# A change to a kernel

A Trainium2 kernel in Tile. Each change is traced through the code before it is run; then its result is given, and at the end why.

## The inputs

From the reference program:

~~~python
D_MODEL = 1024
BATCH = 1
SEQ = 256
DEPTH = 2
HEAD_DIM = 64
BLOCK = 128
ROPE_THETA = 10000.0
EPS = 1e-6
A_HEADS = 8
IDX_HEADS = 4
IDX_DIM = 64
TOPK_MAX = 256
B_Q_HEADS = 8
B_KV_HEADS = 2
WINDOW = 128
C_HEADS = 8
A_WIDTH = A_HEADS * HEAD_DIM
B_WIDTH = B_Q_HEADS * HEAD_DIM
B_KV_WIDTH = B_KV_HEADS * HEAD_DIM
C_WIDTH = C_HEADS * HEAD_DIM
SPLIT_SIZES = (
    A_WIDTH, A_WIDTH, A_WIDTH, A_WIDTH,
    IDX_HEADS * IDX_DIM, IDX_DIM, IDX_HEADS,
    B_WIDTH, B_KV_WIDTH, B_KV_WIDTH, B_WIDTH,
    C_WIDTH, C_WIDTH, C_WIDTH, C_WIDTH,
    D_MODEL, D_MODEL, D_MODEL,
)
D_IN = int(sum(SPLIT_SIZES))
SPLIT_OFFSETS = [int(o) for o in np.cumsum(SPLIT_SIZES)[:-1]]
CTX_LEN = 256
GRID_W = 64
N_MIXERS = 4
GROUP_W = D_MODEL // N_MIXERS
D_MIX = GROUP_W * N_MIXERS
HG_DK = 64
HG_DV = 64
HG_HEADS = GROUP_W // HG_DV
HG_CHUNK = 64
GA_HEADS = GROUP_W // HEAD_DIM
GA_KV = GA_HEADS // 2
DF_V = 64
DF_QK = DF_V // 2
DF_HEADS = GROUP_W // DF_V
WN_KV = WN_HEADS // 2
def setup_inputs(seed=0):
    out = dict(first_inputs(seed))
    for name, value in second_inputs(seed + 1).items():
        if name != "x":
            out[name + "_2"] = value
    return out
def setup_inputs(seed=0):
    import zlib
    import numpy as np
    out = dict(_drawn_inputs(seed))
    spreads = {}
    factors = {'norm_g': 8.0,
     'b_ada': 7.13,
     'sinks': 8.0,
     'w_br_a': 3.265,
     'w_br_b': 3.764,
     'final_g': 2.832,
     'ctx_2': 4.631,
     'b_ada_2': 8.0,
     'hg_lb_logits_2': 8.0,
     'hg_norm_g_2': 45.002,
     'ga_q_norm_g_2': 8.0,
     'ga_k_norm_g_2': 22.012,
     'df_lambda_2': 8.0,
     'df_subln_g_2': 64.0,
     'wn_sink_2': 64.0}
    for name, (base, spread) in spreads.items():
        noise = np.random.default_rng([zlib.crc32(name.encode()), seed]).standard_normal(out[name].shape)
        drawn = base * np.exp(spread * noise) if base else spread * noise
        out[name] = __import__('jax').numpy.asarray(drawn.astype(out[name].dtype))
    for name, factor in factors.items():
        out[name] = (out[name] * factor).astype(out[name].dtype)
    return out
~~~

## The kernel

This version passes the check below. Parts that the changes do not touch are left out, as marked.

~~~python
import math
from collections import deque
from contextlib import ExitStack
import concourse.bass as bass
import concourse.tile as tile
from concourse import mybir
F32 = mybir.dt.float32
F32R = mybir.dt.float32r
BF = mybir.dt.bfloat16
U8 = mybir.dt.uint8
AF = mybir.ActivationFunctionType
OP = mybir.AluOpType
# ... lines 13 to 20 left out
OFF1 = dict(aq=0, ak=512, av=1024, ag=1536, idx=2048, bq=2372, bkv=2884, bg=3140,
# ... lines 22 to 25 left out
def _flat(t):
    n = len(t.shape)
    ax = "abcd"[:n - 1]
    return t.rearrange("p " + " ".join(ax) + " -> p (" + " ".join(ax) + ")")
_CF = (("cfill", (128,)), ("ctri", (128,)), ("cs64", (2, 2, 64)),
       ("cs32", (2, 2, 32)), ("dmask", (4,)))
# ... lines 32 to 37 stand in the diff
    def __getitem__(self, i):
        _, k = i[:2]
        if isinstance(k, int):
            return self.ts[k // 4][(i[0], k % 4) + tuple(i[2:])]
        h = k.start // 4
        return self.ts[h][(i[0], slice(k.start - 4 * h, k.stop - 4 * h)) + tuple(i[2:])]
    def parts(self):
        return [(t, slice(4 * h, 4 * h + 4)) for h, t in enumerate(self.ts)]
# ... lines 46 to 52 stand in the diff
        pool = lambda name, bufs, **k: ctx.enter_context(tc.tile_pool(name=name, bufs=bufs, **k))
        self.const = pool("const", 1)
        self.keep = pool("keep", 1)
        self.wr = pool("wr", 3)
        self.wh = pool("wh", 4)
        self.wl = pool("wl", 4)
        self.wk = pool("wk", 2)
        self.dram = pool("dram", 1, space=bass.MemoryType.DRAM)
        ps = bass.MemoryType.PSUM
        self.pj = pool("pj", 3, space=ps)
        self.lg = pool("lg", 2, space=ps)
        self.tr = pool("tr", 2, space=ps)
        self.py = pool("py", 1, space=ps)
        self.bg = deque()
        self.due = self.rate = 0.0
        self.spare = None
        self.nspare = 0
    def K(self, name, shape, dt=F32, tag=None):
        return self.keep.tile(shape, dt, name=name, tag=tag or name)
    def W(self, name, shape, dt=F32, tag=None):
        tag = tag or name
# ... lines 74 to 81 stand in the diff
        self.nc.tensor.matmul(o, l, r, start=start, stop=stop, skip_group_check=True)
    def T(self, o, i):
        n = i.shape[0]
        self.nc.tensor.transpose(o, i, self.ident[:n, :n])
    def split(self, h, l, x, eng="s"):
        if eng == "s":
            self.nc.scalar.activation(h, x, AF.Copy)
# ... lines 89 to 91 left out
    def load_consts(self):
        nc, I, C = self.nc, self.I, self.const
        cols = C.tile([128, _COLS], F32, name="cols")
        nc.sync.dma_start(out=cols, in_=I["cols"])
        self.colB, self.colA = cols[:, 24:120], cols[:, 120:188]
        self.sel4 = C.tile([128, 128], F32, name="sel4")
        self.ones = C.tile([128, 128], F32, name="ones")
        self.mhalf = C.tile([128, 8], F32, name="mhalf")
        self.cs = C.tile([128, 8, 32], F32, name="cs")
        nc.vector.memset(self.cs, 0.0)
        th = self.W("cth", [128, 24], tag="af")
        nc.scalar.activation(th, cols[:, :24], AF.Tanh, scale=0.5)
        for j in range(3):
            o = 8 * j
            nc.vector.scalar_tensor_tensor(self.cs[:, :, j], th[:, o:o + 8], 1.0, cols[:, o:o + 8],
# ... lines 107 to 116 left out
    def more_consts(self):
        nc, I, C, V = self.nc, self.I, self.const, self.nc.vector
# ... lines 119 to 124 left out
        for t, o, n in ((rows, 0, 280), (dfl, 280, 256)):
            src = I["rows"][o:o + n]
            nc.sync.dma_start(out=t, in_=bass.AP(tensor=src.tensor, offset=src.offset, ap=[[0, 128], [1, n]]))
        self.sink1, self.sink2, self.gq, self.gk = rows[:, :16], rows[:, 16:24], rows[:, 24:152], rows[:, 152:280]
        o = 0
        for name, shape in _CF:
# ... lines 131 to 137 left out
        for name, shape, dt in _CB:
# ... lines 139 to 149 left out
        self.nsink2 = C.tile([128, 8], F32, name="nsink2")
# ... lines 151 to 155 left out
        V.tensor_reduce(sm, pr, axis=AX.X, op=OP.add)
# ... lines 157 to 180 left out
        V.tensor_tensor(self.fA, self.fB, lbs, op=OP.add)
    def raw(self, ap, k0, c0, n, spare=False):
# ... lines 183 to 190 left out
    def wtile(self, ap, c0, n=256, kt=8, pre=None):
        hs, ls = [], []
        for k in range(0, kt, 4):
            r = pre[k // 4] if pre else self.raw(ap, k, c0, n)
            h = self.wh.tile([128, 4, 256], F32R, name="wh", tag="wh")
            l = self.wl.tile([128, 4, 256], F32R, name="wl", tag="wl")
            self.split(h[:, :, :n], l[:, :, :n], r[:, :, :n])
            hs.append(h)
            ls.append(l)
        return tuple(lambda k, c=slice(0, n), t=t: t[k // 4][:, k % 4, c] for t in (hs, ls))
# ... lines 201 to 205 left out
    def fill(self, n, tags):
        keep, self.spare = self.spare, tags
        for _ in range(min(n, len(self.bg))):
            self.bg.popleft()()
        self.spare = keep
    def proj_tok(self, w, n, u):
        p = self.P(self.pj, [128, 2, 256])
        for t in range(2):
            ts = slice(t * 128, t * 128 + 128)
            for k in range(8):
                for i, (a, b) in enumerate(((0, 0), (1, 0), (0, 1))):
                    self.mm(p[:, t, :n], u[a][:, k, ts], w[b](k), start=k == 0 and i == 0,
                            stop=k == 7 and i == 2)
        return p
    def proj_ch(self, w, u, kt=8):
        p = self.P(self.pj, [128, 2, 256])
        for j in range(2):
            cs = slice(j * 128, j * 128 + 128)
            for k in range(kt):
                for i, (a, b) in enumerate(((0, 0), (1, 0), (0, 1))):
                    self.mm(p[:, j, :], w[b](k, cs), u[a][:, k, :], start=k == 0 and i == 0,
                            stop=k == kt - 1 and i == 2)
        return p
    def ada(self, l, blk):
# ... lines 230 to 233 left out
        mod = self.const.tile([128, 24, nv], F32, name=f"mod{blk}{l}")
        def load(n):
            return [self.raw(wa, k, n * 256, 256, True) for k in (0, 4)]
        def job(n, ws=None):
            ws = ws or load(n)
            bias = self.colB[:, 48 * (blk - 1) + 24 * l:48 * (blk - 1) + 24 * l + 24]
            p = self.P(self.pj, [128, 512])
# ... lines 241 to 247 stand in the diff
                self.T(pc[:, j].rearrange("p g v -> p (g v)"), sb[:, 128 * j:128 * j + 128])
            r = self.W("adar", [128, 2, nv])
            nc.vector.tensor_reduce(r, pc[:, :, :, v0:v0 + nv].rearrange("p j g v -> p j v g"), axis=AX.X, op=OP.add)
            nc.vector.scalar_tensor_tensor(mod[:, 2 * n:2 * n + 2, :], r, 0.5,
                                           bias[:, 2 * n:2 * n + 2][:, :, None].to_broadcast([128, 2, nv]),
                                           op0=OP.mult, op1=OP.add)
        return mod, [lambda ws=None, n=n: job(n, ws) for n in range(12)], load
    def chan_sum(self, x, square=False):
        p = self.P(self.lg, [128, 512])
        for k in range(8):
            if square and k % 2 == 0:
                q = self.W("th", [128, 2, 256])
# ... lines 260 to 262 left out
        sb = self.W("cs", [128, 256])
        self.nc.scalar.activation(sb, p[:, :256], AF.Copy)
        return sb
    def mean_row(self, x):
        sb = self.chan_sum(x)
        p = self.P(self.lg, [128, 512])
        self.mm(p[:, :256], self.sel4, sb)
        return p[:, :256]
    def rstd_row(self, x, eps):
        V = self.nc.vector
        sb = self.chan_sum(x, True)
        p = self.P(self.lg, [128, 512])
        for t in range(2):
            self.mm(p[:, 256 + t:257 + t], sb[:, 128 * t:128 * t + 128], self.sel4[:, 0:1])
        c = self.W("rc", [128, 2])
# ... lines 278 to 293 left out
    def rope(self, dst, src, H, cs, D=64, axial=False, dup=False):
        V = self.nc.vector
        n = H * D
        src = src[:, :, :n]
# ... lines 298 to 322 left out
    def tok_to_ch(self, dst, src, scale=1.0, n=2):
# ... lines 324 to 328 left out
    def probs(self, hs, L, logits, nm, ss, nsink=None):
        nc = self.nc
        nh = len(hs)
        p = self.P(self.lg, [128, nh, L])
# ... lines 333 to 335 left out
        nc.vector.tensor_reduce(nmx, p, axis=AX.X, op=OP.max, negate=True)
        if nsink is not None:
            nc.vector.tensor_tensor(nmx, nmx, nsink[:, sl], op=OP.min)
        e = self.W("pe", [128, nh, L])
        for j, h in enumerate(hs):
            nc.scalar.activation(e[:, j, :], p[:, j, :], AF.Exp, bias=nm[:, h:h + 1], accum_out=ss[:, h:h + 1])
        return e
    def p_times_v(self, e, hs, L, y, v):
        nst = L // 128
        p = self.P(self.tr, [128, 4, 128])
        ef = e.rearrange("p h (s c) -> p (h s) c", c=128)
        nb = ef.shape[1]
        for b in range(nb):
            self.T(p[:, b, :], ef[:, b, :])
        pt = self.W("pt", [128, 4, 128])
        self.nc.scalar.activation(pt[:, :nb], p[:, :nb], AF.Copy)
        for j, h in enumerate(hs):
            for s in range(nst):
                self.mm(y[:, h, :], pt[:, j * nst + s, :], v(h, s), start=s == 0, stop=s == nst - 1)
    def softmax_scale(self, nm, ss, H, sink=None):
        nc = self.nc
        if sink is not None:
            es = self.W("es", [128, 8])[:, :H]
            nc.vector.tensor_tensor(es, nm, sink, op=OP.add)
            nc.scalar.activation(es, es, AF.Exp)
            nc.vector.tensor_tensor(ss, ss, es, op=OP.add)
# ... lines 362 to 371 stand in the diff
        nc = self.nc
        th = self.W("th", [128, 2, 256])
        nc.scalar.activation(th, p, AF.Tanh, scale=0.5)
        nc.vector.scalar_tensor_tensor(dst, th, 1.0, p, op0=OP.add, op1=OP.mult)
    def affine_split(self, h, l, x, scale, bias, r=None):
        V = self.nc.vector
        for k in range(8):
            t = self.W("af", [128, 256])
            if r is None:
# ... lines 381 to 385 left out
    def block1(self, l, xT, mod, pre):
        nc, V, A = self.nc, self.nc.vector, self.nc.scalar
        wi = self.I["w_in"][l]
        r = self.rstd_row(xT, EPS)
        g1 = self.W("g1", [128, 8])
        for n in range(0, 8, 2):
            V.scalar_tensor_tensor(g1[:, n:n + 2], mod[:, 8 + n:10 + n, 0], 1.0,
                                   self.colA[:, 8 + 8 * l + n:10 + 8 * l + n], op0=OP.add, op1=OP.mult)
        u = self.pair("u", ("uh", "ul"))
        self.affine_split(u[0], u[1], xT, g1, mod[:, 0:8, 0], r)
        if l == 1:
            self.fill(4, ["a4", "a5", "a6", "g1", "g2", "g3", "t3a", "t3b"])
        def tiles(nm, n):
            for i in range(n):
                yield i, self.wtile(wi, OFF1[nm] + 256 * i)
                self.after_tile()
        f2 = lambda t: t.rearrange("p t h d -> p t (h d)")
        iqT = self.K("iqT", [128, 3, 256], tag="s3")
        iws = self.K("iws", [128, 2, 4])
        w = self.wtile(wi, OFF1["idx"], pre=pre.get("idx"))
        ro = self.W("ro", [128, 2, 4, 64])
# ... lines 407 to 410 left out
        def qk_a(w, dst, sc):
            ro = self.W("ro", [128, 2, 4, 64])
# ... lines 413 to 418 left out
        ro = self.W("ro", [128, 2, 4, 64])
# ... lines 420 to 424 left out
        for t in range(2):
            L = 128 * (t + 1)
            S = self.W("score", [128, 256])[:, :L]
# ... lines 428 to 457 left out
        def gate(m):
            for i, w in tiles(m + "g", 2):
                self.gate_silu(gT[m][:, 2 * i:2 * i + 2], self.proj_ch(w, u))
# ... lines 461 to 475 left out
        for i, w in tiles("bq", 2):
            ro = self.W("ro", [128, 2, 4, 64])
            self.rope(ro, self.proj_tok(w, 256, u), 4, self.cs1)
            self.tok_to_ch(bqT[:, 2 * i:2 * i + 2], f2(ro), 0.125)
        for i, w in tiles("bkv", 1):
            p = self.proj_tok(w, 256, u)
            A.activation(bv, p[:, :, 128:256], AF.Copy)
            ro = self.W("ro", [128, 2, 4, 64])
            self.rope(ro.rearrange("p t (h a) d -> p t h a d", a=2), p, 2, self.cs1, dup=True)
            self.tok_to_ch(bkT, f2(ro))
        ysB = self.causal_softmax(8, ("n1", "t2"), bqT, lambda h: bkT[64 * (h % 2):64 * (h % 2) + 64, h // 4],
# ... lines 487 to 489 left out
                                  sink=self.sink1[:, 8 * l:8 * l + 8], nsink=self.nsink1[:, 8 * l:8 * l + 8])
# ... lines 491 to 493 left out
        for mi, m in enumerate("acb"):
# ... lines 495 to 499 left out
            for n in range(4):
                cs = slice(2 * n, 2 * n + 2)
# ... lines 502 to 510 left out
        g4 = self.W("g4", [128, 8])
# ... lines 512 to 526 left out
    def weights_t(self, e, hs, L, nm, ss, sink=None):
# ... lines 528 to 543 left out
        pt = self.W("pt", [128, 4, 128])
        nc.scalar.activation(pt[:, :nb], p[:, :nb], AF.Copy)
        return pt
    def causal_softmax(self, H, tags, qT, kT, v, mask, sink=None, nsink=None):
        ys = []
        for t in range(2):
            L = 128 * (t + 1)
            nh, nst = 512 // L, t + 1
            nm, ss = self.stat("nm"), self.stat("ss")
# ... lines 553 to 576 left out
    def stick(self, qT, kT, v, g, Y):
        nc, V, A = self.nc, self.nc.vector, self.nc.scalar
# ... lines 579 to 617 left out
        V = self.nc.vector
# ... lines 619 to 630 left out
    def residual(self, n, r, g, b, name):
        V = self.nc.vector
        if g is not None:
            ag = self.W("mg", [128, 8])
            V.tensor_scalar(ag, g, ALPHA, None, op0=OP.mult)
        if b is not None:
            ab = self.W("mb", [128, 8])
            V.tensor_scalar(ab, b, ALPHA, None, op0=OP.mult)
        for k in range(8):
            if r is None:
# ... lines 641 to 643 left out
            if b is not None:
# ... lines 645 to 649 left out
    def norm_layer(self, x):
        V = self.nc.vector
        s = self.mean_row(x)
        for k in range(0, 8, 2):
            V.scalar_tensor_tensor(x[:, k:k + 2], s[:, None, :].to_broadcast([128, 2, 256]), -1.0 / 1024,
                                   x[:, k:k + 2], op0=OP.mult, op1=OP.add)
        return self.rstd_row(x, LN_EPS)
    def forget(self, l, d, p, FT, KT):
        V = self.nc.vector
        th = self.W("th", [128, 2, 256])
        self.nc.scalar.activation(th, p, AF.Tanh, scale=0.5)
        for c in range(2):
            i = 2 * d + c
# ... lines 663 to 669 stand in the diff
            cmp_ = self.W("gc", [128, 2, 2, 2, 32])
            ks = self.W("kc", [128, 2, 256])
            V.tensor_tensor(ks, KT[:, 0], KT[:, 1], op=OP.add)
        def rhs(h, t0, w, b):
            a = QT[64 * (h % 2):64 * (h % 2) + 64, 0, h // 2, t0:t0 + 1]
            return _ap(QT, a, [[2 * b, w // (2 * b)], [512 + b, 2], [1, b]])
        def small(lhs, rh, first, mask):
            for a in range(2):
# ... lines 678 to 684 left out
                if first:
                    A.activation(cmp_[:, a], p, AF.Copy)
                else:
                    V.copy_predicated(cmp_[:, a].rearrange("p c t n -> p (c t) n"),
                                      mask[:, None, :].to_broadcast([128, 4, 32]),
                                      p.rearrange("p c t n -> p (c t) n"))
        def diag_view(a, base, st):
            return _ap(att, att[:, 0, a, 0, base:base + 1], [[256, 2], [st, 2], [1, 128]])
        if out:
            small(ks, lambda h, t0: QT[64 * (h % 2):64 * (h % 2) + 64, 0, h // 2, t0:t0 + 32], True, None)
            V.tensor_tensor(QT[:, 1], QT[:, 0], FT[:, 1], op=OP.mult)
            V.tensor_tensor(QT[:, 0], QT[:, 0], FT[:, 0], op=OP.mult)
        for lev in range(8):
            b = 1 << lev
            if out and b < 128:
                kc = self.W("kc", [128, 2, 256])
                A.activation(_ap(kc, kc, [[b, 2], [2 * b, 256 // b], [1, b]]),
# ... lines 702 to 730 left out
            if out:
                q = _ap(QT, QT, [[512 + b, 2], [2 * b, nb], [1, b]])
                V.tensor_tensor(q, q, _ap(FT, FT[:, 0, 0, b:b + 1], [[512 - b, 2], [2 * b, nb], [0, b]]), op=OP.mult)
            k = _ap(KT, KT, [[512 + b, 2], [2 * b, nb], [1, b]])
            V.tensor_tensor(k, k, _ap(FT, FT[:, 1, 0, b:b + 1], [[-(512 + b), 2], [2 * b, nb], [0, b]]), op=OP.mult)
            if lev < 7:
                f = _ap(FT, FT, [[2 * b, 2 * nb]])
                V.tensor_tensor(f, f, _ap(FT, FT[:, 0, 0, b:b + 1], [[2 * b, 2 * nb]]), op=OP.mult)
        ns = None
        if state:
            kt = self.K("ktok", [128, 4, 2, 128], tag="a4")
            for c in range(4):
                if c % 2 == 0:
                    p = self.P(self.tr, [128, 2, 2, 128])
                for t in range(2):
                    self.T(p[:, c % 2, t], KT[:, c // 2, c % 2, 128 * t:128 * t + 128])
                if c % 2:
                    A.activation(kt[:, c - 1:c + 1], p, AF.Copy)
            ns = self.K("S0", [128, 4, 128], tag="b2")
            V.memset(ns, 0.0)
            p = self.P(self.tr, [128, 4, 128])
            for c in range(4):
                for t in range(2):
                    self.mm(p[:, c], kt[:, c, t], v(t, c % 2), start=t == 0, stop=t == 1)
            for a in range(2):
# ... lines 756 to 762 stand in the diff
            if S0 is not None:
                for d in range(2):
                    for ct in range(2):
                        self.mm(y[:, t, 2 * ct:2 * ct + 2], QT[:, 1 - d, ct, 128 * t:128 * t + 128],
                                S0[:, 2 * d + ct], start=first, stop=False)
                        first = False
            for h in range(4):
                for s in range(2):
                    self.mm(y[:, t, h], att[:, s, h % 2, h // 2, 128 * t:128 * t + 128],
                            v(s, h // 2)[:, 64 * (h % 2):64 * (h % 2) + 64], start=first, stop=h == 3 and s == 1)
                    first = False
        y = y.rearrange("p t h d -> p (t h) d")
# ... lines 775 to 788 stand in the diff
            nm, ss = self.stat("nm"), self.stat("ss")
            pts = {}
            for hs in ([[0, 2], [1, 3]] if nh == 2 else [[h] for h in range(4)]):
                def logits(p):
                    for j, h in enumerate(hs):
                        b = 64 * (h % 2)
                        self.mm(p[:, j, :], qT[b:b + 64, h // 2, t * 128:t * 128 + 128],
                                kT[b:b + 64, h // 2, k0:k0 + L], start=j == 0, stop=masks is None)
                    if masks is not None:
                        m, st = masks[t]
                        self.mm(p[:, :, 128 * st:128 * st + 128], self.identb, m, start=False, stop=True)
                e = self.probs(hs, L, logits, nm, ss, nsink)
                pt = self.weights_t(e, hs, L, nm, ss, sink)
                for j, h in enumerate(hs):
                    pts[h] = pt[:, j * nst:j * nst + nst]
                if h % 2:
                    for c in range(h // 2 if nh == 1 else 0, h // 2 + 1):
                        for s in range(nst):
# ... lines 807 to 816 stand in the diff
        for t in range(2):
            nm, ss = self.stat("nm"), self.stat("ss")
            for h in range(4):
                qz = self.W("qz", [128, 2, 128])
                ct = h // 2
                mo = 2 * (h % 2)
                V.tensor_tensor(qz, qT[:, ct:ct + 1, t * 128:t * 128 + 128].to_broadcast([128, 2, 128]),
                                self.dmask[:, mo:mo + 2, None].to_broadcast([128, 2, 128]), op=OP.mult)
                es = []
                for ms in ([[0], [1]] if L == 512 else [[0, 1]]):
                    def logits(p):
                        for j, m in enumerate(ms):
                            self.mm(p[:, j, :], qz[:, m], kT[:, ct, k0:k0 + L])
                    e = self.probs([2 * h + m for m in ms], L, logits, nm, ss)
                    es += [e[:, j, :] for j in range(len(ms))]
                c = self.W("dc", [128, 1])
                V.reciprocal(c, ss[:, 2 * h + 1:2 * h + 2])
                V.scalar_tensor_tensor(c, ss[:, 2 * h:2 * h + 1], self.nlam[:, l:l + 1], c, op0=OP.mult, op1=OP.mult)
                V.scalar_tensor_tensor(es[0], es[1], c, es[0], op0=OP.mult, op1=OP.add)
                self.p_times_v(es[0][:, None, :], [0], L, y[:, 4 * t + h:4 * t + h + 1], lambda _, s, h=h: v(h, s))
            V.reciprocal(r[:, 4 * t:4 * t + 4], ss[:, 0:8:2])
        sq = self.sumsq(y)
        V.tensor_tensor(sq, sq, r, op=OP.mult)
# ... lines 840 to 861 stand in the diff
        for g in (self.gq, self.gk):
            t = self.W("csg", [128, 2, 2, 64])
            gl = g[:, 64 * l:64 * l + 64]
            gs = gl.rearrange("p (b a d) -> p b a d", b=2, a=2)[:, :, ::-1, :]
            for tt in range(2):
                V.tensor_tensor(t[:, tt, 0], self.cs64[:, tt, 0], gl, op=OP.mult)
                V.tensor_tensor(t[:, tt, 1].rearrange("p (b a d) -> p b a d", b=2, a=2),
                                self.cs64[:, tt, 1].rearrange("p (b a d) -> p b a d", b=2, a=2), gs, op=OP.mult)
            out.append(t)
        return out
    def block2(self, l, R, H, mod, context_done):
        nc, V, A = self.nc, self.nc.vector, self.nc.scalar
        wi = self.I["w_in_2"][l]
        st = ("c", "x")
        qs = st if l == 0 else ("x",)
        si = {"x": 0, "c": 1}
        key = {s: slice(256 * si[s], 256 * si[s] + 256) for s in st}
        k0L = {"x": (0, 512), "c": (256, 256)}
        f2 = lambda t: t.rearrange("p t h d -> p t (h d)")
# ... lines 881 to 889 stand in the diff
            self.after_tile()
        def gate(m):
            streams(self.wtile(wi, 2816 + 256 * m), qs, lambda s, w: self.gate_silu(
                G[s][:, 2 * m:2 * m + 2], self.proj_ch(w, H[s])))
        def mixer_a(ss):
            for s in ss:
                FT[s], KT[s] = (self.K(n + s, [128, 2, 2, 256], tag=tag[n + s]) for n in ("FT", "KT"))
                ai[s] = self.K("ai" + s, [128, 2, 256], tag=tag["ai" + s])
                QT[s] = self.K("QT" + s, [128, 2, 2, 256], tag=tag["QT" + s]) if s in qs else None
            for d in range(2):
                streams(self.wtile(wi, 512 + 256 * d), ss, lambda s, w: self.forget(
                    l, d, self.proj_ch(w, H[s]), FT[s], KT[s]))
            q = [s for s in ss if s in qs]
            if q:
                streams(self.wtile(wi, 0), q, lambda s, w: self.gate_silu(QT[s][:, 0], self.proj_ch(w, H[s])))
# ... lines 905 to 912 stand in the diff
            A.activation(xn, p[:, :, :n], AF.Copy)
            sq = self.W("th", [128, 2, 256])[:, :, :n]
            A.activation(sq, xn, AF.Square)
            r = self.W("rec", [128, 8])[:, :2 * H_]
            V.tensor_reduce(r, sq.rearrange("p t (h d) -> p t h d", d=64), axis=AX.X, op=OP.add)
            self.rstd_small(r, r)
            V.tensor_tensor(xn.rearrange("p t (h d) -> p t h d", d=64), xn.rearrange("p t (h d) -> p t h d", d=64),
                            r.rearrange("p (t h) -> p t h", t=2)[:, :, :, None].to_broadcast([128, 2, H_, 64]),
                            op=OP.mult)
            return xn
        def q_b(s, w):
            xn = normed(self.proj_tok(w, 256, H[s]), 4)
            ro = self.W("ro", [128, 2, 4, 64])
            if s == "x":
                self.rope(ro, xn, 4, csq, axial=True)
            else:
                V.tensor_tensor(ro, xn.rearrange("p t (h d) -> p t h d", d=64),
                                self.gq[:, None, None, 64 * l:64 * l + 64].to_broadcast([128, 2, 4, 64]), op=OP.mult)
            self.tok_to_ch(qB[:, si[s]], f2(ro), 0.125)
        def kv_b(s, w):
            p = self.proj_tok(w, 256, H[s])
            A.activation(vB[:, 2 * si[s]:2 * si[s] + 2], p[:, :, 128:], AF.Copy)
            xn = normed(p, 2)
            ro = self.W("ro", [128, 2, 4, 64])
            rk = ro.rearrange("p t (k a) d -> p t k a d", a=2)
            if s == "x":
                self.rope(rk, xn, 2, csk, axial=True, dup=True)
            else:
                for t in range(2):
                    V.tensor_tensor(rk[:, t], xn[:, t].rearrange("p (k d) -> p k d", k=2)[:, :, None]
                                    .to_broadcast([128, 2, 2, 64]),
                                    self.gk[:, None, None, 64 * l:64 * l + 64].to_broadcast([128, 2, 2, 64]), op=OP.mult)
            self.tok_to_ch(kB[:, :, key[s]], f2(ro))
# ... lines 946 to 953 stand in the diff
            if s == "x":
                self.rope(f2(ro).rearrange("p t (h d) -> p t h d", d=32), p, 8, self.cs32, D=32, axial=True)
            else:
                A.activation(f2(ro), p, AF.Copy)
            self.tok_to_ch(dst, f2(ro))
# ... lines 959 to 966 stand in the diff
            if s == "x":
                self.rope(ro, p, 4, self.cs64, axial=True)
            else:
                A.activation(f2(ro), p, AF.Copy)
            self.tok_to_ch(qD[:, si[s]], f2(ro), 0.125)
        def kv_d(s, w):
            p = self.proj_tok(w, 256, H[s])
            A.activation(vD[:, 2 * si[s]:2 * si[s] + 2], p[:, :, 128:], AF.Copy)
            ro = self.W("ro", [128, 2, 4, 64])
            rk = ro.rearrange("p t (k a) d -> p t k a d", a=2)
            if s == "x":
                self.rope(rk, p, 2, self.cs64, axial=True, dup=True)
            else:
                for t in range(2):
                    A.activation(rk[:, t], p[:, t, :128].rearrange("p (k d) -> p k d", k=2)[:, :, None]
                                 .to_broadcast([128, 2, 2, 64]), AF.Copy)
            self.tok_to_ch(kD[:, :, key[s]], f2(ro))
# ... lines 984 to 1006 stand in the diff
                w = self.wtile(self.I["w_out_2"][l], 256 * n)
                p = self.proj_ch(w, Y)
                for j in range(2):
                    k = 2 * n + j
                    V.scalar_tensor_tensor(X[:, k], p[:, j], g2[:, k, si[s]:si[s] + 1], X[:, k],
# ... lines 1012 to 1063 stand in the diff
def build(ctx, tc, I, out, dbg=None):
    N = Net(ctx, tc, I, out, dbg)
    nc = N.nc
    def flush(left=0):
        while len(N.bg) > left:
            N.bg.popleft()()
    N.load_consts()
    mod, jobs, load = N.ada(0, 1)
    N.spare = ["t3a", "t3b", "a1", "a2", "a3", "a4", "a5", "a6", "a7", "g1", "g2", "g3", "t1"]
    ws = {0: load(0)}
    N.ident = N.const.tile([128, 128], F32, name="ident")
    nc.sync.dma_start(out=N.ident, in_=I["ident"])
    ws[4] = load(4)
    xT = N.K("xT", [128, 8, 256])
    nc.sync.dma_start(out=xT, in_=I["x"])
# ... lines 1079 to 1081 left out
    pre = {"idx": [N.raw(N.I["w_in"][0], k, OFF1["idx"], 256) for k in (0, 4)]}
    t = N.K("pre", [128, 8, 256], tag="t2")
    for k in (0, 4):
        nc.sync.dma_start(out=t[:, k:k + 4], in_=N.I["w_in"][0][k * 128:k * 128 + 512, :256].rearrange(
            "(k p) n -> p k n", p=128))
    pre["aq"] = [t[:, 0:4], t[:, 4:8]]
    t = N.K("pre", [128, 8, 68], tag="n2")
    nc.sync.dma_start(out=t, in_=N.I["w_in"][0][:, OFF1["idx"] + 256:OFF1["idx"] + 324].rearrange(
        "(k p) n -> p k n", p=128))
    pre["iw"] = [t[:, 0:4], t[:, 4:8]]
    N.load_cs1()
    N.spare = ["t3a", "t3b"]
    N.bg.extend(jobs[8:])
    for l in range(2):
        nmod, jobs, _ = N.ada(1, 1) if l == 0 else N.ada(0, 2)
        N.bg.extend(jobs)
        N.rate = 0.32 if l == 0 else 0.2
        N.due = -2.0 if l == 0 else 0.0
# ... lines 1100 to 1106 stand in the diff
    def stream(l, s, x, r, g, b, mod):
        H[s] = N.pair("h" + s, {"x": ("uh", "ul"), "c": ("t1", "t2")}[s])
        sc, bi = N.mod_cols(g, b, mod, 0 if s == "x" else 1)
        N.affine_split(H[s][0], H[s][1], x, sc, bi, r)
        if s == "x" or l == 0:
            R[s] = N.residual(x, r, g, b, f"res{s}{l}")
    stream(0, "c", X, None, None, None, mod)
    stream(0, "x", xT, N.rstd_row(xT, EPS), N.colA[:, 0:8], None, mod)
    nmod, jobs, _ = N.ada(1, 2)
    N.bg.extend(jobs)
    N.rate = 0.8
    ln = lambda l: (N.colA[:, 24 + 8 * l:32 + 8 * l], N.colA[:, 40 + 8 * l:48 + 8 * l])
# ... lines 1119 to 1125 stand in the diff
    g, b = ln(1)
    for k in range(8):
        nc.vector.scalar_tensor_tensor(xT[:, k], xT[:, k], g[:, k:k + 1], r, op0=OP.mult, op1=OP.mult)
        nc.scalar.activation(xT[:, k], xT[:, k], AF.Identity, bias=b[:, k:k + 1])
        nc.sync.dma_start(out=out[:, k], in_=xT[:, k])
_INS = ["w_ada", "w_in", "w_br_a", "w_br_b", "w_br_c", "w_out", "w_in_2", "w_out_2", "w_ada_2"]
def _arrays(inputs):
# ... lines 1133 to 1135 left out
    col = lambda n: inputs[n].reshape(-1, 128).T
    twice = lambda n: np.concatenate([inputs[n].T, inputs[n].T], 0)
# ... lines 1138 to 1179 left out
def kernel(**inputs):
# ... lines 1181 to 1185 left out
    I = {n: nc.dram_tensor(n, a.shape, mybir.dt.from_np(a.dtype), kind="ExternalInput").ap()
# ... lines 1187 to 1193 left out
~~~

## The check

Each version is built for the chip and then run in the instruction-level simulator with its race detector on. The run must end, and the outputs must be finite and agree with the reference within bounds. A version can fail by a data race, a semaphore race, a deadlock, NaN or inf, wrong values, a read of memory that it has not written, or a refusal by the build. The simulator fills memory that was never written with NaN and refuses most reads of bytes that still belong to an earlier tile. Tile gives a tile its slot at its first write; tiles of one tag take their slots in the order in which the code first writes them, while other ready work may be reordered; a deadlock over slots is found when the kernel is built.

## Change 1, to the kernel above

~~~diff
--- before.py
+++ after.py
@@ -32,6 +32,7 @@
 _COLS = 188
 _CB = (("identb", (128,), BF), ("bandm", (3, 128), BF), ("gmask", (5, 32), U8), ("gmask32", (128,), U8),
        ("gmask64", (128,), U8))
+ORDER = ("aSsqkvBbpCDgFcdO", "eSKfsqkvbpcdg")
 class Halves:
     def __init__(self, ts):
         self.ts = ts
@@ -46,7 +47,7 @@
 def _parts(t):
     return t.parts() if isinstance(t, Halves) else [(t, slice(0, 8))]
 class Net:
-    BUFS = {"th": 3, "pe": 3, "ro": 2, "rt2": 1, "pt": 4, "rstd": 1, "score": 1, "adas": 1, "cs": 1, "rc": 1, "g1": 1, "g2": 1, "g4": 1}
+    BUFS = {"th": 3, "pe": 3, "ro": 2, "rt2": 1, "pt": 3, "kc": 1, "gc": 1, "rstd": 1, "score": 1, "cs": 1, "rc": 1, "g1": 1, "g2": 1, "g4": 1}
     def __init__(self, ctx, tc, I, out, dbg=None):
         self.tc, self.nc, self.I, self.out = tc, tc.nc, I, out
         self.dbg = dbg or (lambda *a: None)
@@ -74,8 +75,8 @@
         return self.wk.tile(shape, dt, name=name, tag=tag, bufs=self.BUFS.get(tag))
     def P(self, pool, shape, dt=F32):
         return pool.tile(shape, dt, name="ps")
-    def halves(self, name):
-        return Halves([self.K(name + t, [128, 4, 256], tag=t) for t in ("t3a", "t3b")])
+    def halves(self, name, tags):
+        return Halves([self.K(name, [128, 4, 256], tag=t) for t in tags])
     def pair(self, name, tags):
         return tuple(self.K(name + s, [128, 8, 256], F32R, tag=t) for s, t in zip("hl", tags))
     def mm(self, o, l, r, start=True, stop=True):
@@ -241,7 +242,7 @@
             for k in range(8):
                 g = 32 * (k % 4)
                 self.mm(p[g:g + 32, :256], self.cs[:, k, :], ws[k // 4][:, k % 4, :], start=k < 4, stop=k >= 4)
-            sb = self.W("adas", [128, 256])
+            sb = self.W("adas", [128, 256], tag="score")
             nc.scalar.activation(sb, p[:, :256], AF.Copy)
             pc = self.P(self.tr, [128, 2, 4, 32])
             for j in range(2):
@@ -362,10 +363,9 @@
         r = self.W("rec", [128, 8])[:, :H]
         nc.vector.reciprocal(r, ss)
         return r
-    def y_scale(self, y, r, H, tag=None):
-        ysb = self.K("ys", [128, H, 64], tag=tag) if tag else self.W("ysb", [128, H, 64])
-        self.nc.vector.tensor_tensor(ysb, y, r[:, :, None].to_broadcast([128, H, 64]), op=OP.mult)
-        return ysb
+    def y_scale(self, y, r, ys):
+        self.nc.vector.tensor_tensor(ys.rearrange("p (h d) -> p h d", d=64), y,
+                                     r[:, :, None].to_broadcast([128, 8, 64]), op=OP.mult)
     def stat(self, name):
         return self.W(name, [128, 8])
     def gate_silu(self, dst, p):
@@ -663,7 +663,7 @@
             V.tensor_scalar(FT[:, 1 - d, c], th[:, c], self.fB[:, l, i:i + 1], self.fA[:, l, i:i + 1],
                             op0=OP.mult, op1=OP.add)
         V.tensor_scalar(KT[:, d], FT[:, 1 - d], -0.5, 0.5, op0=OP.mult, op1=OP.add)
-    def gla(self, FT, KT, QT, out, state, S0, v, atag, ytag):
+    def gla(self, FT, KT, QT, out, state, S0, v, atag, ys):
         nc, V, A = self.nc, self.nc.vector, self.nc.scalar
         if out:
             att = self.K("att", [128, 2, 2, 2, 256], tag=atag)
@@ -756,7 +756,7 @@
                 r = slice(64 * a, 64 * a + 64)
                 A.activation(ns[r, :, r], p[r, :, r], AF.Copy)
         if not out:
-            return None, ns
+            return ns
         y = self.P(self.py, [128, 2, 4, 64])
         for t in range(2):
             first = True
@@ -775,14 +775,15 @@
         ss = self.sumsq(y)
         r = self.W("rec", [128, 8])
         self.rstd_small(r, ss)
-        return self.y_scale(y, r, 8, ytag), ns
+        self.y_scale(y, r, ys())
+        return ns
     def sumsq(self, y):
         sq = self.W("th", [128, 8, 64])
         self.nc.scalar.activation(sq, y, AF.Square)
         ss = self.W("ssq", [128, 8])
         self.nc.vector.tensor_reduce(ss, sq, axis=AX.X, op=OP.add)
         return ss
-    def gqa(self, qT, kT, k0, L, v, ytag, masks=None, sink=None, nsink=None):
+    def gqa(self, qT, kT, k0, L, v, ys, masks=None, sink=None, nsink=None):
         nh, nst = 512 // L, L // 128
         y = self.P(self.py, [128, 2, 256])
         for t in range(2):
@@ -807,10 +808,8 @@
                             for a in range(2):
                                 self.mm(y[64 * a:64 * a + 64, c, 128 * t:128 * t + 128], v(c, s),
                                         pts[2 * c + a][:, s], start=s == 0, stop=s == nst - 1)
-        ys = self.K("ys", [128, 2, 256], tag=ytag)
-        self.nc.scalar.activation(ys, y, AF.Copy)
-        return ys
-    def diff(self, l, qT, kT, k0, L, v, ytag):
+        self.nc.scalar.activation(ys().rearrange("p (c n) -> p c n", c=2), y, AF.Copy)
+    def diff(self, l, qT, kT, k0, L, v, ys):
         V = self.nc.vector
         y = self.P(self.py, [128, 8, 64])
         r = self.W("rec", [128, 8])
@@ -840,22 +839,19 @@
         V.tensor_tensor(sq, sq, r, op=OP.mult)
         self.rstd_small(sq, sq)
         V.tensor_tensor(r, r, sq, op=OP.mult)
-        return self.y_scale(y, r, 8, ytag)
-    def finish2(self, ys, g, gain=None):
+        self.y_scale(y, r, ys())
+    def finish2(self, ys, g, chan, gain):
         V = self.nc.vector
-        if len(ys.shape) == 3 and ys.shape[2] == 256:
-            V.tensor_tensor(g, ys, g, op=OP.mult)
+        if chan:
+            V.tensor_tensor(g, ys.rearrange("p (c n) -> p c n", c=2), g, op=OP.mult)
             return
         p = self.P(self.tr, [128, 2, 2, 128])
-        src = ys.rearrange("p (t h) d -> p t (h d)", t=2)
+        src = ys.rearrange("p (t n) -> p t n", t=2)
         for j in range(2):
             for t in range(2):
                 self.T(p[:, j, t], src[:, t, 128 * j:128 * j + 128])
         p = p.rearrange("p j t n -> p j (t n)")
-        if gain is None:
-            V.tensor_tensor(g, p, g, op=OP.mult)
-        else:
-            V.scalar_tensor_tensor(g, p, gain, g, op0=OP.mult, op1=OP.mult)
+        V.scalar_tensor_tensor(g, p, gain, g, op0=OP.mult, op1=OP.mult)
     def qk_gain(self, l):
         V = self.nc.vector
         out = []
@@ -881,9 +877,18 @@
         csq, csk = self.qk_gain(l)
         G, ys, FT, KT, QT, ai, S0 = {}, {}, {}, {}, {}, {}, {}
         tag = dict(FTc="a4", KTc="a5", QTc="a6", aic="n1", atc="at", FTx="a1", KTx="a2", QTx="a3", aix="b1", atx="xT",
-                   kB="g1", vB="s3", kC="g3", Ax="a1", Bx="a5", Cx="a3", Dx="a2", Ac="a6", Bc="a4", Cc="at", Dc="b1")
+                   kB="g1", vB="s3", kC="g3", qD="t3a", kD="t3b", vD="n1", Ac="a6", Ax="a1", Bc="w1", Bx="w1", Cc="at",
+                   Dc="at", Cx="a3", Dx="a3")
         if l == 1:
-            tag.update(FTc="t3a", KTc="t3b", kB="a6", vB="at", kC="a4")
+            tag.update(FTc="t3a", KTc="t3b", kB="a6", vB="at", kC="a4", qD="g3", vD="w2")
+        pairs = {}
+        def out_tile(m, s):
+            t = tag[m + s]
+            if t not in pairs:
+                pairs[t] = [self.K("ys", [128, 2, 512], tag=t), 0]
+            ys[m, s] = pairs[t][0][:, pairs[t][1]]
+            pairs[t][1] += 1
+            return ys[m, s]
         def streams(w, ss, act):
             for s in ss:
                 act(s, w)
@@ -905,8 +910,9 @@
             streams(self.wtile(wi, 256), ss, lambda s, w: A.activation(
                 ai[s], self.proj_tok(w, 256, H[s]), AF.Copy))
         def scan(s):
-            ys["A", s], S0[s] = self.gla(FT[s], KT[s], QT[s], s in qs, s == "c", S0["c"] if s == "x" else None,
-                                         lambda tt, c: ai[s][:, tt, 128 * c:128 * c + 128], tag["at" + s], tag["A" + s])
+            S0[s] = self.gla(FT[s], KT[s], QT[s], s in qs, s == "c", S0["c"] if s == "x" else None,
+                             lambda tt, c: ai[s][:, tt, 128 * c:128 * c + 128], tag["at" + s],
+                             lambda: out_tile("A", s))
         def normed(p, H_):
             n = 64 * H_
             xn = self.W("th", [128, 2, 256])[:, :, :n]
@@ -946,8 +952,8 @@
         def mixer_b(s):
             k0, L = k0L[s]
             vo = 2 * si[s]
-            ys["B", s] = self.gqa(qB[:, si[s]], kB, k0, L,
-                                  lambda c, q: vB[:, vo + q, 64 * c:64 * c + 64], tag["B" + s])
+            self.gqa(qB[:, si[s]], kB, k0, L,
+                     lambda c, q: vB[:, vo + q, 64 * c:64 * c + 64], lambda: out_tile("B", s))
         def qk_c(s, w, dst):
             p = self.proj_tok(w, 256, H[s])
             ro = self.W("ro", [128, 2, 4, 64])
@@ -959,8 +965,8 @@
         def mixer_c(s):
             k0, L = k0L[s]
             vo = 2 * si[s]
-            ys["C", s] = self.diff(l, qC[:, si[s]], kC, k0, L, lambda h, q: vC[:, vo + q, 64 * h:64 * h + 64],
-                                   tag["C" + s])
+            self.diff(l, qC[:, si[s]], kC, k0, L, lambda h, q: vC[:, vo + q, 64 * h:64 * h + 64],
+                      lambda: out_tile("C", s))
         def q_d(s, w):
             p = self.proj_tok(w, 256, H[s])
             ro = self.W("ro", [128, 2, 4, 64])
@@ -984,23 +990,23 @@
         def mixer_d(s):
             k0, L = k0L[s]
             vo = 2 * si[s]
-            ys["D", s] = self.gqa(qD[:, si[s]], kD, k0, L,
-                                  lambda c, q: vD[:, vo + q, 64 * c:64 * c + 64], tag["D" + s],
-                                  masks=[(self.bandm[:, 1], 1), (self.bandm[:, 2], 0)] if s == "x" else None,
-                                  sink=self.sink2[:, 4 * l:4 * l + 4], nsink=self.nsink2[:, 4 * l:4 * l + 4])
+            self.gqa(qD[:, si[s]], kD, k0, L,
+                     lambda c, q: vD[:, vo + q, 64 * c:64 * c + 64], lambda: out_tile("D", s),
+                     masks=[(self.bandm[:, 1], 1), (self.bandm[:, 2], 0)] if s == "x" else None,
+                     sink=self.sink2[:, 4 * l:4 * l + 4], nsink=self.nsink2[:, 4 * l:4 * l + 4])
         sub = self.W("sub", [128, 1])
         V.tensor_scalar(sub, self.colA[:, 58 + l:59 + l], 1.0 - self.lam_init[l], None, op0=OP.mult)
         gains = {"A": self.colA[:, 56 + l:57 + l], "B": None, "C": sub, "D": None}
         def finish(s):
             for i, m in enumerate("ABCD"):
-                self.finish2(ys[m, s], G[s][:, 2 * i:2 * i + 2], gains[m])
-        g2 = self.W("g2", [128, 8, 2])
-        V.tensor_scalar(g2, mod[:, 16:24], 0.5, None, op0=OP.mult)
+                self.finish2(ys[m, s], G[s][:, 2 * i:2 * i + 2], m in "BD", gains[m])
         def output(s):
+            g2 = self.W("g2", [128, 8, 2])
+            V.tensor_scalar(g2, mod[:, 16:24], 0.5, None, op0=OP.mult)
             Y = self.pair("y" + s, {"x": ("uh", "ul"), "c": ("t1", "t2")}[s])
             for k in range(0, 8, 2):
                 self.split(Y[0][:, k:k + 2], Y[1][:, k:k + 2], G[s][:, k:k + 2])
-            X = self.K("Xx", [128, 8, 256], tag="xT") if s == "x" else self.halves("X")
+            X = self.K("Xx", [128, 8, 256], tag="xT") if s == "x" else self.halves("X", ("a2", "g1"))
             for t, ks in _parts(X):
                 nc.sync.dma_start(out=t, in_=R[s][:, ks])
             for n in range(4):
@@ -1012,52 +1018,54 @@
                                            op0=OP.mult, op1=OP.add)
                 self.after_tile()
             return X, self.norm_layer(X)
-        first = [("c", "x")] if l == 0 else [("c",), ("x",)]
         qB = self.K("qB", [128, 2, 2, 256], tag="a7")
         kB = self.K("kB", [128, 2, 512], tag=tag["kB"])
         vB = self.K("vB", [128, 4, 128], tag=tag["vB"])
-        for ss in first:
-            mixer_a(ss)
+        T = {}
+        def need(n, shape, t):
+            if n not in T:
+                T[n] = self.K(n, shape, tag=t)
+            return T[n]
+        def proj_b(ss):
             q = [s for s in ss if s in qs]
             if q:
                 streams(self.wtile(wi, 1024), q, q_b)
             streams(self.wtile(wi, 1280), ss, kv_b)
-            for s in ss:
-                scan(s)
-            if ss == ("c",):
-                kC = self.K("kC", [128, 2, 512], tag=tag["kC"])
-                streams(self.wtile(wi, 1792), ss, lambda s, w: qk_c(s, w, kC[:, :, key[s]]))
-        qC = self.K("qC", [128, 2, 2, 256], tag="g2")
-        if l == 0:
-            kC = self.K("kC", [128, 2, 512], tag=tag["kC"])
-        vC = self.K("vC", [128, 4, 256], tag="n2")
-        streams(self.wtile(wi, 1536), qs, lambda s, w: qk_c(s, w, qC[:, si[s]]))
-        streams(self.wtile(wi, 1792), first[-1], lambda s, w: qk_c(s, w, kC[:, :, key[s]]))
-        streams(self.wtile(wi, 2048), st, lambda s, w: A.activation(
-            vC[:, 2 * si[s]:2 * si[s] + 2], self.proj_tok(w, 256, H[s]), AF.Copy))
-        for s in qs:
-            mixer_b(s)
-        qD = self.K("qD", [128, 2, 2, 256], tag="a7")
-        kD = self.K("kD", [128, 2, 512], tag="g1")
-        vD = self.K("vD", [128, 4, 128], tag="s3")
-        streams(self.wtile(wi, 2304), qs, q_d)
-        streams(self.wtile(wi, 2560), st, kv_d)
-        self.spare = None
-        if l == 0:
-            mixer_c("c")
-            mixer_d("c")
-        else:
-            mixer_c("x")
-            mixer_d("x")
-        for s in qs:
-            G[s] = self.K("Gx", [128, 8, 256], tag="xT") if s == "x" else self.halves("G")
-        for m in range(4):
-            gate(m)
-        if l == 0:
-            finish("c")
-            mixer_c("x")
-            mixer_d("x")
-            context_done(*output("c"))
+        def keys_c(ss):
+            nonlocal kC
+            kC = need("kC", [128, 2, 512], tag["kC"])
+            streams(self.wtile(wi, 1792), ss, lambda s, w: qk_c(s, w, kC[:, :, key[s]]))
+        def queries_c():
+            nonlocal qC
+            qC = need("qC", [128, 2, 2, 256], "g2")
+            streams(self.wtile(wi, 1536), qs, lambda s, w: qk_c(s, w, qC[:, si[s]]))
+        def values_c():
+            nonlocal vC
+            vC = need("vC", [128, 4, 256], "n2")
+            streams(self.wtile(wi, 2048), st, lambda s, w: A.activation(
+                vC[:, 2 * si[s]:2 * si[s] + 2], self.proj_tok(w, 256, H[s]), AF.Copy))
+        def proj_d():
+            nonlocal qD, kD, vD
+            qD = self.K("qD", [128, 2, 2, 256], tag=tag["qD"])
+            kD = self.K("kD", [128, 2, 512], tag=tag["kD"])
+            vD = self.K("vD", [128, 4, 128], tag=tag["vD"])
+            streams(self.wtile(wi, 2304), qs, q_d)
+            streams(self.wtile(wi, 2560), st, kv_d)
+        def gates(ms):
+            for s in qs:
+                if s not in G:
+                    G[s] = self.K("Gx", [128, 8, 256], tag="xT") if s == "x" else self.halves("G", ("a4", "a5"))
+            for m in ms:
+                gate("ABCD".index(m))
+        qC = kC = vC = qD = kD = vD = None
+        steps = dict(a=lambda: (mixer_a(("c", "x")), proj_b(("c", "x"))), e=lambda: (mixer_a(("c",)), proj_b(("c",))),
+                     f=lambda: (mixer_a(("x",)), proj_b(("x",))), S=lambda: scan("c"), s=lambda: scan("x"),
+                     q=queries_c, k=lambda: keys_c(qs), K=lambda: keys_c(("c",)), v=values_c, p=proj_d,
+                     B=lambda: mixer_b("c"), b=lambda: mixer_b("x"), C=lambda: mixer_c("c"), c=lambda: mixer_c("x"),
+                     D=lambda: mixer_d("c"), d=lambda: mixer_d("x"), g=lambda: gates("ABCD"), h=lambda: gates("AB"),
+                     i=lambda: gates("CD"), F=lambda: finish("c"), O=lambda: context_done(*output("c")))
+        for step in ORDER[l]:
+            steps[step]()
         finish("x")
         self.dbg(f"Gx{l}", G["x"])
         return output("x")
@@ -1100,7 +1108,7 @@
         N.block1(l, xT, mod, pre if l == 0 else {})
         flush(4)
         mod = nmod
-    X = N.halves("cT")
+    X = N.halves("cT", ("t3a", "t3b"))
     for t, ks in X.parts():
         nc.sync.dma_start(out=t, in_=I["ctx_2"][:, ks])
     H, R = {}, {}
@@ -1119,7 +1127,8 @@
     def context_done(x, r):
         flush()
         stream(1, "c", x, r, *ln(0), nmod)
-    N.fill(4, ["a7", "g1", "g2", "g3"])
+    N.spare = None
+    N.fill(2, ["a7", "g1", "g2", "g3"])
     x, r = N.block2(0, R, H, mod, context_done)
     stream(1, "x", x, r, *ln(0), nmod)
     xT, r = N.block2(1, R, H, nmod, None)
~~~

### Trace

1. Hunks in order.
 - `ORDER`: new step strings.
 - `BUFS`: `pt` 4→3; `kc` and `gc` from the pool default of 2 to 1; `adas` dropped.
 - `halves`: takes its tags as an argument.
 - `ada`: `sb` moves to tag `score`.
 - `y_scale`: writes into a given AP.
 - `gla`, `gqa`, `diff`: take a callable `ys`; `gla` returns only `ns`.
 - `finish2`: takes `chan, gain`.
 - `block2`: new tag map, `out_tile` pairs, `scan` and the mixers, `g2` inside `output`, X halves on a2/g1, body turned into steps.
 - `build`: cT halves on t3a/t3b; `N.spare = None`; `fill(2, ...)`.

2. Python names. `qC = kC = vC = qD = kD = vD = None` binds every nonlocal in `block2` before a step runs. `T` and `need` also precede the loop. All letters of both strings exist in `steps`. Argument tuples such as `context_done(*output("c"))` run inside lambdas, so nothing starts early. Does another caller use the old `y_scale` signature? The printed callers are `gla` and `diff`, both changed. Lines 553-576 and 579-617 are left out and cannot be checked. In print, `weights_t` takes `ss` and `sink`, and `gqa` follows it with a plain copy and no `y_scale`.

3. Output layouts. `out_tile` makes `[128, 2, 512]` F32, 4096 bytes, and hands out `[:, 0]`, then `[:, 1]`, each `[128, 512]`. `gla` writes y in the order (t h) d; `finish2` reads `"p (t n) -> p t n"` with n = 256, which is h*64+d. `diff` indexes `y[:, 4*t+h]`, the same order. `gqa` writes (c n) with n = 256, and the `chan` branch reads (c n), selected by `m in "BD"`. A and C get `colA[:, 56+l:57+l]` and `sub`, both `[128,1]`, so dropping the `None` branch loses nothing. Tiles with one user (a6, a1, and w1 in layer 1) leave half 1 unwritten, and nothing reads it. The PSUM source with an SBUF second operand is one PSUM tensor input, which the Trainium skill's PSUM page allows.

4. Slots in layer 0, `aSsqkvBbpCDgFcdO`; each keep tag has one slot, so a new tile's first write waits for the old tile's last access.
 - `a`: a4/a5/n1/a6 for c, a1/a2/b1/a3 for x; qB a7, kB g1, vB s3.
 - `S`: att in `at`; `ktok` in a4 after FT's last use in the level loop; S0 in b2. The tile from `ys()` is first written after the y matmuls, and a6 is taken when QTc has been read out.
 - `s`: att in xT (8192 bytes, as xT), S0 read, Ax into a1 after FTx.
 - `q k v`: g2, g3, n2. In layer 0 `keys_c(qs)` covers both streams.
 - `B b`: w1, both halves.
 - `p`: qD t3a and kD t3b, 4096 bytes each, the size of the cT halves; vD n1 after aic was last read in `S`.

5. Could a background job still put weights into t3a or t3b between qD's write and mixer_d? `N.spare = None` precedes `N.fill(2, ...)`, and `fill` restores `keep`, now None. Jobs run by `after_tile` therefore find no spare tags. The body of `raw` is left out; the old code also set `self.spare = None` in `block2`. The question closes on `self.spare = keep`.

6. Remaining layer 0.
 - `C D`: pair in `at`, after att(c).
 - `g`: G[c] halves on a4/a5; `ktok` and KTc ended in `S`. G[x] takes xT after att(x). Gate m=1 slices 2:4 into half 0 and m=2 slices 4:6 into half 1, so `Halves` splits correctly.
 - `F`: reads a6, w1[0], at[0], at[1], all written.
 - `c d`: pair in a3 after QTx.
 - `O`: Y in t1/t2, the slots of H[c], whose last projection was in `g`. X on a2 (KTx, ended in `s`) and g1 (kB, ended in `b`). Then `stream(1,"c")` reuses t1/t2 after the Y matmuls.
 - `finish("x")` reads a1, w1[1], a3[0], a3[1]; nothing took those tags meanwhile, since X went to a2 and g1. Xx takes xT only after the splits have read G[x].

7. Layer 1, `eSKfsqkvbpcdg`.
 - `e`: FTc t3a, KTc t3b, aic n1 follow qD, kD, vD of layer 0, last read in `d`. kB a6, vB `at`: Ac ended in `F` and the C/D pair too.
 - `S`: `out` is false, so no att competes with vB in `at`, and `ktok` uses a4 after G[c].
 - `K`: kC in a4 after `ktok`. `need` hands the same tile back in `k`, so `("c",)` fills 256:512 and `("x",)` fills 0:256 before `c` reads 512 columns.
 - `f s`: a1, a2, a3, b1 and xT are free; H[c] stays in t1/t2 for `v` and `p`, and no Y(c) is made here.
 - `b`: w1. `p`: qD g3 (old kC of layer 0 ended), kD t3b (KTc ended in `S`), vD w2, kv_d over both streams.
 - `c d g`: a3 pair after QTx, G[x] in xT after att(x). No tag is taken early.

8. Work pool. With `pt` at 3, how many are live in `gqa`? L=256 has groups [0,2] and [1,3], two tiles before the PV matmuls. L=512 has one tile per head, consumed at each odd h, again two. `diff` consumes each at once. `causal_softmax` at t=1 makes four two-head groups over 8 heads; its consuming lines are left out, so this remains a small risk. `kc` at 1: `ks` is last printed in `small(ks, ...)` before the level loop, and each level makes a fresh `kc`; its readers lie in left-out lines. `gc` is made once per `gla`, and `scan("x")` follows all of `scan("c")`.

9. `adas` on `score`, one slot. A job popped between S's first write and last read would have its `sb` wait for S, and would be a cycle if S's remaining accesses depended on that `sb`. Printed pops come from `after_tile` in `tiles` and streams and from `fill` at the start of `block1`; S is made in the later `for t in range(2)` loop. Lines 428-457 are left out, so whether a job is issued there is not shown. In `block2` no score tile exists. Inside a job, `sb` is written once and read by two transposes.

10. `g2` has one buffer and moved into `output`. Its c tile is last read in the residual adds, before `output("x")` allocates the next. `mod` must be complete when `output` reads it. The order of jobs against `nmod` holds because `context_done` begins with `flush()`, with all jobs issued before `stream(1, ...)`. `fill(2)` leaves two more jobs for later tiles, which run in `after_tile` before `output("c")` reads `mod`.

11. Space. Savings: `pt` 2048, `kc` 2048, `gc` 1024, `adas` 1024 bytes. The new pairs sit in slots already of 4096 bytes or more, except w1, which adds 4096 bytes, and w2 adds 2048 for vD. The total cannot be formed.

12. Weighing. No printed line gives an early slot claim, a missing writer or a changed layout. The riskiest new access is `ys` pair a3 and w1 living until `finish("x")` across `O`; `self.halves("X", ("a2", "g1"))` closes it, because it avoids both tags. Residual risks are the unseen parts of `block1` for `score` and `pt`, which would appear as a slot deadlock, and then space for w1. The forecast is a pass.

Verdict before the run: it passes the check (chance of passing: 79 in 100).

### Result

The version passed the check.

## Why change 1 passed

A near version deadlocked:

~~~text
DeadlockException: Deadlock detected!
Tile g2_12460 (needed by I-12461, InstTensorScalarPtr from kernel.py::1004) is waiting for a slot of tag 'g2' (without tag= or offset=, a tile's tag is its name) of pool 'wk' (bufs=1); all of that tag's slots are held by g2_12049.
Tile ys_10458 (needed by I-10459, InstActivation from kernel.py::811) is waiting for a slot of tag 'w1' of pool 'keep' (bufs=1); all of that tag's slots are held by ys_10299.
Tile ps_10769 (needed by I-10791, InstMatmult from kernel.py::83) is waiting for a slot of tag 'ps' (without tag= or offset=, a tile's tag is its name) of pool 'py' (bufs=1); all of that tag's slots are held by ps_10301.
[cut]
~~~

From that version to this one:

~~~diff
--- before.py
+++ after.py
@@ -886,6 +886,7 @@
             t = tag[m + s]
             if t not in pairs:
-                pairs[t] = iter(self.K("ys", [128, 2, 512], tag=t)[:, i] for i in range(2))
-            ys[m, s] = next(pairs[t])
+                pairs[t] = [self.K("ys", [128, 2, 512], tag=t), 0]
+            ys[m, s] = pairs[t][0][:, pairs[t][1]]
+            pairs[t][1] += 1
             return ys[m, s]
         def streams(w, ss, act):
~~~

The easiest place to break was `out_tile`. Two outputs share one tag whose `keep` pool has one slot, and both must live until `finish`. The passing lines call `self.K` only under `if t not in pairs`, store that one tile, and hand out `pairs[t][0][:, pairs[t][1]]` with index 0, then 1.

The near version put `self.K(...)` inside a generator, so each `next(pairs[t])` made a new tile. In layer 0, `mixer_b("c")` wrote ys_10299 under `w1`, and `mixer_b("x")` needed ys_10458 there. That agrees with the message: the `InstActivation` from `gqa` waits while ys_10299 holds the slot. ys_10299 is read in `finish("c")`, which comes after `C` and `D` in `ORDER[0]`. ps_10301, likely the `y` tile of `mixer_b("x")`, holds the one slot of `py` until that activation runs, so ps_10769, likely the `y` of `mixer_c("c")`, cannot start. The read of ys_10299 in `finish("c")` needs the gates, and `gate_silu` takes a `th` tile that comes after the `th` tile of `sumsq` in `mixer_c("c")`, which needs that `y`; so the cycle likely closes there. The `g2` line is likely a consequence: g2_12049 belongs to an output that never finishes.

The rule comes from the message and the code: a second tile of a one-slot tag waits for the first one's last reader.

On a chip. No chip run of this version is shown, and a pass in the simulator leaves that open.

The trace in hindsight. The forecast was right. Step 3 decided it: one `[128, 2, 512]` tile, halves 0 and 1. It stated the single allocation without testing it as the risk; step 12 ranked the lifetime of a3 and w1 across `O` instead.

Step 8 is false at "each level makes a fresh `kc`": `b < 128` gives seven of eight levels, and only with `out`. "`gc` is made once per `gla`" is also false: layer 1's `scan("c")` has `out` false and makes none.

Step 9's "Printed pops come from" list omits `flush`, the `after_tile` in `output` and `N.fill(2, ...)` in `build`.

Steps 5, 8, 9 and 11 leaned on left-out lines. The pass settles slot deadlock over `score`, `pt` and `kc`, and space for w1, in the checker.

To carry over. When two outputs are packed into one tile of a one-slot tag, check that the allocating call runs once per pair and not once per half, for instance inside a lazy generator; then check whether the first half's reader comes after the second half's write.
